# A change to a kernel

A Trainium2 kernel in raw Bass. Each change is traced through the code before it is run; then its result is given, and at the end why.

## The inputs

From the reference program:

~~~python
D_MODEL = 2048
BATCH = 1
SEQ = 256
DEPTH = 1
ATTN_WIDTH = D_MODEL // 2
ATTN_HEAD_DIM = 128
N_ATTN_HEADS = ATTN_WIDTH // ATTN_HEAD_DIM
SSM_WIDTH = D_MODEL - ATTN_WIDTH
SSM_HEAD_DIM = 64
N_SSM_HEADS = SSM_WIDTH // SSM_HEAD_DIM
N_SSM_GROUPS = 2
SSM_HEADS_PER_GROUP = N_SSM_HEADS // N_SSM_GROUPS
D_STATE = 128
SSM_CONV = 4
SSM_CHUNK = 256
SSM_CONV_CH = SSM_WIDTH + 2 * N_SSM_GROUPS * D_STATE
MOBA_BLOCK = 256
MOBA_TOPK = 3
MOBA_Q_CHUNK = 32
REL_BUCKETS = 32
REL_MAX_DIST = 128
FFN_DIM = 5632
FFN_CONV = 3
IN_COLS = 3 * ATTN_WIDTH + 2 * SSM_WIDTH + 2 * N_SSM_GROUPS * D_STATE + N_SSM_HEADS
EPS = 1e-6
D_MIX = D_MODEL
D_RWKV = D_MIX // 2
RWKV_HEAD = 64
RWKV_HEADS = D_RWKV // RWKV_HEAD
D_POOL = D_MIX - D_RWKV
POOL_WINDOWS = (2, 4, 8, 16)
N_POOL_GROUPS = len(POOL_WINDOWS)
POOL_GROUP = D_POOL // N_POOL_GROUPS
DECAY_LORA = max(32, int(round(1.8 * D_RWKV ** 0.5 / 32)) * 32)
AAA_LORA = max(32, int(round(1.8 * D_RWKV ** 0.5 / 32)) * 32)
def setup_inputs(seed=0):
    out = dict(first_inputs(seed))
    for name, value in second_inputs(seed + 1).items():
        if name != "x":
            out[name + "_2"] = value
    return out
def setup_inputs(seed=0):
    import zlib
    import numpy as np
    out = dict(_drawn_inputs(seed))
    spreads = {}
    factors = {'b_ada': 3.378,
     'norm_mix_g': 2.854,
     'attn_norm_g': 4.889,
     'conv_ssm_b': 8.0,
     'd_skip': 21.514,
     'ssm_norm_g': 4.38,
     'norm_ffn_g': 3.214,
     'conv_ffn_b': 8.0,
     'b_ada_2': 3.534,
     'w2_2': 2.808,
     'a0_2': 5.474,
     'ln_x_w_2': 5.15,
     'ln_x_b_2': 33.223,
     'pool_b_2': 21.428,
     'conv_b_2': 8.0,
     'pool_scale_2': 3.737,
     'norm2_g_2': 3.203}
    for name, (base, spread) in spreads.items():
        noise = np.random.default_rng([zlib.crc32(name.encode()), seed]).standard_normal(out[name].shape)
        drawn = base * np.exp(spread * noise) if base else spread * noise
        out[name] = jnp.asarray(drawn.astype(out[name].dtype))
    for name, factor in factors.items():
        out[name] = (out[name] * factor).astype(out[name].dtype)
    return out
~~~

## The kernel

This version passes the check below. Parts that the changes do not touch are left out, as marked.

~~~python
from contextlib import ExitStack
import numpy as np
import concourse.bass as bass
from concourse import mybir
F32 = mybir.dt.float32
F32R = mybir.dt.float32r
ALU = mybir.AluOpType
ACT = mybir.ActivationFunctionType
AX_X = mybir.AxisListType.X
P = 128
D = 2048
T = 256
KT = D // P
WIDTH = 1024
HT = WIDTH // P
# ... lines 16 to 44 left out
U_RKV = U_POOL + 8
U_OUT2 = U_RKV + 24
# ... lines 47 to 109 left out
        self.eng, self.sem, self.off, self.k = eng, sem, 0, 0
# ... lines 111 to 118 left out
def build_program(nc, a, out):
    with ExitStack() as ctx:
        def sem(name):
            return ctx.enter_context(nc.semaphore(name))
# ... lines 123 to 131 left out
        with ExitStack() as under:
            rk_a = sb(under, "rk_a", [P, 4, T])
            y_raw = sb(under, "y_raw", [P, 4, T])
            pool_raw = sb(under, "pool_raw", [P, HT, T])
        x = sb(ctx, "x", [P, KT, T])
        h_hi = sb(ctx, "h_hi", [P, KT, T], F32R)
        h_lo = sb(ctx, "h_lo", [P, KT, T], F32R)
# ... lines 139 to 183 left out
        with ExitStack() as s:
# ... lines 185 to 199 left out
            with ExitStack() as t:
                wk = [sb(t, f"wk{i}", [P, 6, T]) for i in range(2)]
                ar = [sb(t, f"ar{i}", [P, 2, T]) for i in range(2)]
# ... lines 203 to 214 left out
        x_kept = nc.dram_tensor("x_kept", [P, KT, T], F32, kind="Internal")
        scratch = nc.dram_tensor("bias_rows", [HEADS, 384], F32, kind="Internal")
        w_loaded = [sem(f"w_loaded{i}") for i in range(4)]
        ada_loaded = [sem(f"ada_loaded{i}") for i in range(2)]
        par_in, c_in, c2_in, x_in, relb_in = sem("par_in"), sem("c_in"), sem("c2_in"), sem("x_in"), sem("relb_in")
        hi_ready, lo_ready = sem("hi_ready"), sem("lo_ready")
        units_used = sem("units_used")
        act_evac, dve_evac = sem("act_evac"), sem("dve_evac")
        ada_done, mod_done, c_ready = sem("ada_done"), sem("mod_done"), sem("c_ready")
        dve_step = sem("dve_step")
        sq_ready, sq_used, var_ready, root_ready, rstd_ready = (
            sem("sq_ready"), sem("sq_used"), sem("var_ready"), sem("root_ready"), sem("rstd_ready"))
        n_t, n_hi, n_lo = sem("n_t"), sem("n_hi"), sem("n_lo")
        x_ready = sem("x_normed")
        hid_tap, hid_silu, hid_prod, hid_hi_s, hid_lo_s = (
            sem("hid_tap"), sem("hid_silu"), sem("hid_prod"), sem("hid_hi_ready"), sem("hid_lo_ready"))
        down_evac = sem("down_evac")
# ... lines 232 to 238 stand in the diff
            return t3[:, bass.ds(j, 1), :].rearrange("p a t -> p (a t)")
        def col(t2, j):
# ... lines 241 to 244 left out
        def S(name):
            if name not in made:
                made[name] = sem(name)
            return made[name]
        STATS = [16, 4, 4, 8, 16, 16, 16, 16, 16]
        sq_base = [sum(STATS[:i]) for i in range(len(STATS) + 1)]
        N_H1, N_SSM, N_ATT, N_F1, N_H2, N_POOL, N_RWKV, N_F2 = 0, 16, 24, 32, 48, 64, 72, 80
# ... lines 252 to 264 left out
        def down_order(e_next):
            first = 8 * (e_next % 2)
# ... lines 267 to 269 left out
        def _(sp):
            def load_w(u, slot, first=False):
                if not first:
                    sp.wait_ge(units_used, u - 1)
                src = a["w_stream"][bass.ds(u, 1)].rearrange("a p n -> p (a n)")
                sp.dma_start(w_raw[:, slot], src).then_inc(w_loaded[slot], 16)
            def units(u0, u1):
# ... lines 277 to 284 left out
            sp.dma_start(ada_c[:], a["c"].partition_broadcast(P)).then_inc(c_in, 16)
            def load_first_ada(q, slot, first=False):
                if not first:
                    sp.wait_ge(ada_done, q - 3)
                src = a["ada_stream"][bass.ds(q, 1)].rearrange("a p n -> p (a n)")
                sp.dma_start(w_raw[:, slot], src).then_inc(w_loaded[slot], 16)
            for q in range(4):
                load_first_ada(q, q, True)
            sp.dma_start(par[:], a["params"]).then_inc(par_in, 16)
            sp.dma_start(x[:], a["x_t"]).then_inc(x_in, 16)
            sp.dma_start(ident[:], a["consts"][:, CCOL["ident"]:CCOL["ident"] + P]).then_inc(con_in, 16)
            sp.dma_start(ones[:], a["consts"][:, CCOL["ones"]:CCOL["ones"] + P]).then_inc(con_in, 16)
            sp.dma_start(tri[:], a["consts"][:, CCOL["tri"]:CCOL["tri"] + T]).then_inc(con_in, 16)
            sp.dma_start(relb[:], a["rel_bias"]).then_inc(relb_in, 16)
# ... lines 299 to 301 left out
            for i in range(4):
                sp.wait_ge(ada_done, ADA_FIRST - 3 + i)
                load_w(i, i, True)
            units(4, U_OUT1 + 4)
            sp.wait_ge(bias_built, 1)
            sp.dma_start(scratch.ap(), bias_row[:]).then_inc(bias_out, 16)
            sp.wait_ge(bias_out, 16)
            for b in range(2):
                if b:
                    sp.wait_ge(n_lo, N_ATT)
                else:
                    sp.wait_ge(S("ssm_y"), 8)
                src = bass.AP(tensor=scratch, offset=b * 4 * 384, ap=[[1, P], [384, 4], [1, T]])
                sp.dma_start(bias[b][:], src).then_inc(bias_in[b], 16)
            units(U_OUT1 + 4, U_LORA + 4)
            sp.wait_ge(x_ready, 16)
            sp.dma_start(x_kept.ap(), x[:]).then_inc(x_out, 16)
            sp.dma_start(pool_w[:], a["pool_w_2"]).then_inc(pool_in, 16)
            sp.dma_start(recip[:].rearrange("p a t -> p (a t)"), a["consts"][:, CCOL["recip"]:CCOL["recip"] + 1024]).then_inc(pool_in, 16)
            sp.dma_start(wcon[:], a["consts"][:, CCOL["head64"]:CCOL["tri"]]).then_inc(wkv_con_in, 16)
            def load_lora_wa(i):
                src = a["lora_wa"][2 * i:2 * i + 2].rearrange("a p n -> p a n")
                sp.dma_start(lora_wa[:], src).then_inc(lora_wa_in, 16)
            def load_lora_g(i):
                src = a["lora_g"][2 * i:2 * i + 2].rearrange("a p k n -> p a k n")
                sp.dma_start(lora_g[:], src).then_inc(lora_g_in, 16)
            load_lora_g(0)
            sp.wait_ge(n_lo, N_POOL)
            sp.dma_start(scan_m[:], a["consts"][:, CCOL["scan"]:CCOL["scan"] + T]).then_inc(wkv_con_in, 16)
            load_lora_wa(0)
            u = U_LORA + 4
            for i in range(4):
                fifth = U_RKV + 6 * i + 10
# ... lines 335 to 344 stand in the diff
                if i:
                    sp.wait_ge(S("g_mm"), 2 * i)
                    load_lora_g(i)
            units(u, UNITS)
            for j in range(4):
                sp.wait_ge(x_ready, 16 + 4 * j + 4)
                sp.dma_start(out[:, 4 * j:4 * j + 4], x[:, 4 * j:4 * j + 4]).then_inc(stored, 16)
            sp.wait_ge(stored, 64)
# ... lines 353 to 375 left out
        def rkv_tile(i, n, s):
            return rkv_tiles(i, n)[:, s]
        def rkv_chunk(i, n):
            return C_RKV + 3 * i + n, U_RKV + 6 * i + 2 * n
        def beside(i):
            if i < 3:
                return [(U_RKV + 6 * (i + 1) + j, C_RKV + 3 * (i + 1) + j // 2, 8 * (j % 2), j % 2 == 0) for j in range(6)]
            return [(U_OUT2 + j, OUT2 + j, 8, True) for j in range(8)]
        def wkv_pe(pe, mm, pair, i):
            head64 = wk_const("head64", P)
            both = groups(i)
            units = beside(i)
            if i == 3:
                pe.wait_ge(n_lo, N_RWKV)
            pair(*units[0])
            pe.wait_ge(lora_wa_in, 16 * i + 16)
# ... lines 392 to 396 left out
            pair(*units[1])
            for s, g, b in both:
                pe.wait_ge(S("vc"), g + 1)
                for t in range(2):
                    last = nc.tensor.transpose(ps[:, b + 2, T + t * P:T + t * P + P], ar[s][:, 0, t * P:t * P + P], ident[:])
# ... lines 402 to 405 left out
            pair(*units[2])
            pair(*units[3])
            for s, g, b in both:
# ... lines 409 to 416 stand in the diff
                    for k, src in ((0, 5), (2, 4)):
                        for h, p in enumerate(HALVES):
                            for e, rows in enumerate(HALVES):
                                tt = slice(P * t + 64 * h, P * t + 64 * h + 64)
                                o = (4 * t + k) * 64
                                mm(ps[p, b + e, o:o + P], wk[s][rows, src, tt], ar[s][rows, :, tt], start=True, stop=True)
            for s, g, b in both:
                pe.wait_ge(S("rk_read"), g + 1)
            for s, g, b in both:
                for t in range(2):
                    for h, p in enumerate(HALVES):
                        for e, rows in enumerate(HALVES):
                            tt = slice(P * t + 64 * h, P * t + 64 * h + 64)
                            o = T + P * s + 64 * t
# ... lines 431 to 441 stand in the diff
                            last = mm(ps[p, b + 2, w * 64:w * 64 + 64], NL[p, w], inv_t[s][p, w], start=True, stop=True)
# ... lines 443 to 505 left out
            for s, g, b in both:
                pe.wait_ge(S("u"), of(i, 4, 3, s))
                for k, src, n in ((0, u_tok[s], 0), (1, tok[s][:, 2], 2)):
                    for t in range(2):
                        for h, p in enumerate(HALVES):
                            for e, rows in enumerate(HALVES):
                                last = mm(ps[rows, b + h, T + t * 64:T + t * 64 + 64], src[p, t, rows],
# ... lines 513 to 521 stand in the diff
                mm(ps[:, b + 2, 0:T], lora_g[0:32, s, 1, :], g_in[0:32, 1], start=False,
                   stop=True).then_inc(S("g_mm"), 1)
# ... lines 524 to 529 stand in the diff
            pe.nop().then_inc(units_used, 2)
            def stat(s, tiles=None, b=0):
# ... lines 532 to 537 left out
            def three(o, hi, lo, r_hi, r_lo, first, last, **kw):
                mm(o, hi, r_hi, start=first, stop=False, **kw)
                mm(o, hi, r_lo, start=False, stop=False, **kw)
                return mm(o, lo, r_hi, start=False, stop=last, **kw)
            def chunk(u0, e0, n0, kind, n_all=UNITS, i0=0):
                def body(c, par_):
                    pe.wait_ge(act_evac, c + (e0 + 1))
                    pe.wait_ge(dve_evac, c + (e0 + 1))
                    for i in range(i0, 4):
                        pe.wait_ge(lo_ready, 4 * c + (u0 + i + 1))
                        pe.wait_ge(n_lo, min(n0 + (16 if kind == "tile" else 4 * i + 4), n_all))
# ... lines 549 to 561 left out
                        else:
                            for kk in range(4):
                                k = 4 * i + kk
                                w = slice(kk * 512, kk * 512 + 512)
                                for j in range(2):
                                    o, t = ps[:, 4 * par_ + j, :], slice(j * P, j * P + P)
                                    mm(o, h_hi[:, k, t], w_h[:, w], start=k == 0, stop=False)
                                    mm(o, h_lo[:, k, t], w_h[:, w], start=False, stop=False)
                                    last = mm(o, h_hi[:, k, t], w_l[:, w], start=False, stop=k == KT - 1)
                        last.then_inc(units_used, 1)
                return body
            def down(u0, hc0, e_next, n):
                pe.wait_ge(act_evac, e_next + 2)
                pe.wait_ge(dve_evac, e_next + 2)
                def body(b, first=False):
                    for i in range(4):
# ... lines 578 to 580 left out
                        for j in range(16):
                            w = slice(j * P, j * P + P)
                            o = ps[:, j // 2, (j % 2) * T:(j % 2) * T + T]
                            last = three(o, w_h[:, w], w_l[:, w], at(hid_hi, 4 * b + i),
                                         at(hid_lo, 4 * b + i), first and i == 0 and j % 2 == 0, False,
                                         skip_group_check=True)
                        last.then_inc(units_used, 1)
                body(0, True)
                with pe.Fori(1, n // 4) as b:
                    body(b)
# ... lines 591 to 609 stand in the diff
                w_h, w_l = w_hi[:, u % 2], w_lo[:, u % 4]
                o = ps[:, (C_LORA + i // 2) % 2, (i % 2) * T:(i % 2) * T + T]
                for k in range(KT):
                    if i == 0:
                        pe.wait_ge(n_lo, N_H2 + k + 1)
                    w = slice(k * P, k * P + P)
                    last = three(o, w_h[:, w], w_l[:, w], h_hi[:, k], h_lo[:, k], k == 0, k == KT - 1)
                last.then_inc(units_used, 1)
# ... lines 618 to 622 left out
            pe.wait_ge(act_evac, OUT1 + 2)
            pe.wait_ge(dve_evac, OUT1 + 2)
# ... lines 625 to 653 left out
            pe.wait_ge(n_lo, N_ATT)
# ... lines 655 to 711 left out
            for i in range(HT // 2):
                wkv_pe(pe, mm, pair, i)
            for j in range(8):
                pair(U_OUT2 + 8 + j, OUT2 + 8 + j, 0, True, None if j else N_RWKV)
# ... lines 716 to 724 left out
            down(U_DN2B, 2 * FFN_A + FFN_B, UP2B + FFN_B, 2 * FFN_B)
            stat(8)
# ... lines 727 to 739 stand in the diff
                A(wk[s][:, 2], ps[:, b + 1, 0:T], ACT.Sigmoid, bias=pcol("a0", g)).then_inc(S("gates"), 1)
# ... lines 741 to 746 stand in the diff
                nc.scalar.copy(tok[s][:, 2], ps[:, b + 2, T:512].rearrange("p (b t) -> p b t", b=2)).then_inc(S("v_tok"), 1)
            hi_unit(units[3])
            if i < 3:
                evac(i + 1, 0)
# ... lines 751 to 760 left out
                A(wtmp[s][:, 0], wtmp[s][:, 0], ACT.Exp, scale=-EXPM05).then_inc(S("decay_exps"), 1)
            for u in units[4:6]:
# ... lines 763 to 779 stand in the diff
                    nc.scalar.copy(wtmp[s][:, 2], ps[:, b + 2, 0:T]).then_inc(S("yt"), 1)
                if m == 0:
                    for s, g, b in both:
# ... lines 783 to 788 stand in the diff
                        nc.scalar.copy(mv[s][:].rearrange("p a b v -> p (a b v)"), ps[:, b, 0:T]).then_inc(S("mv"), 1)
            for q in range(4):
                p = slice(64 * (q % 2), 64 * (q % 2) + 64)
# ... lines 792 to 803 stand in the diff
            for s, g, b in both:
                act.wait_ge(S("y_ln"), g + 1)
                A(wtmp[s][:, 1], wtmp[s][:, 1], ACT.Exp, scale=-0.5).then_inc(S("y_rsqrt"), 1)
            if i >= 2:
                for s, g, b in both:
                    act.wait_ge(n_t, N_RWKV + g + 1)
                    nc.scalar.copy(h_hi[:, g], wtmp[s][:, 2]).then_inc(n_hi, 1)
        @block.scalar
        def _(act):
            A = nc.scalar.activation
            act.nop().then_inc(act_evac, 2)
            def hi(c, i, u0):
# ... lines 816 to 819 left out
                act.wait_ge(units_used, 4 * c + (u0 + i + 1))
                nc.scalar.copy(w_hi[:, slot % 2], w_raw[:, slot]).then_inc(hi_ready, 1)
            def hi_unit(u):
                act.wait_ge(w_loaded[u % 4], 16 * (u // 4 + 1 + ADA_FIRST // 4))
                act.wait_ge(units_used, u + 1)
                nc.scalar.copy(w_hi[:, u % 2], w_raw[:, u % 4]).then_inc(hi_ready, 1)
            def chunk_done(c, u0):
                act.wait_ge(units_used, 4 * c + (u0 + 4 + 2))
            def stat(s, tiles, dst_free, down_done=None):
                act.wait_ge(n_lo, dst_free)
# ... lines 830 to 839 left out
            def norm(n0, dst, shifts):
                for k in range(len(shifts)):
                    act.wait_ge(n_t, n0 + k + 1)
                    A(h_hi[:, dst + k], tmp[:, (n0 + k) % 4], ACT.Identity, bias=shifts[k]).then_inc(n_hi, 1)
# ... lines 844 to 870 left out
            def in1_evac(c, par_):
                chunk_done(c, U_IN1)
                if c == 0:
                    act.nop().then_inc(act_evac, 1)
                elif c < 4:
# ... lines 876 to 879 left out
                    last.then_inc(act_evac, 1)
                elif c < 8:
                    j = 4 * (c - 4)
                    nc.scalar.copy(qk[:, j:j + 2], ps[:, 4 * par_:4 * par_ + 2, 0:T]).then_inc(act_evac, 1)
                elif c < 10:
                    j = 4 * (c - 8)
                    A(z_ssm[:, j:j + 4], ps[:, 4 * par_:4 * par_ + 4, 0:T], ACT.Silu).then_inc(act_evac, 1)
                else:
                    o = 512 * (c - 10)
                    nc.scalar.copy(v_tok[:, 0, o:o + 512], ps[:, 4 * par_, :]).then_inc(act_evac, 1)
            def in1_silu(c, par_):
                if 1 <= c < 4:
                    act.wait_ge(dve_evac, c + 3)
# ... lines 893 to 922 left out
            for b in range(2):
                act.wait_ge(S("probs_turned"), b + 1)
                nc.scalar.copy(prob_t[b][:], ps[:, 4 * b:4 * b + 4, 0:384]).then_inc(S("prob_t"), 1)
            for b in range(2):
                act.wait_ge(S("pv"), b + 1)
                nc.scalar.copy(qk[:, 4 * b:4 * b + 4], ps[:, 4 * b:4 * b + 4, 0:T]).then_inc(S("att_out"), 1)
# ... lines 929 to 932 left out
            def skip_evac(u0):
                def f(c, par_):
                    act.nop().then_inc(act_evac, 1)
                return (f, none, none)
            def hidden(e0, u0, hc0, par_name):
                def taps(c, par_):
# ... lines 939 to 943 left out
                    last.then_inc(act_evac, 1)
                def silu(c, par_):
                    act.wait_ge(dve_evac, c + (e0 + 3))
                    A(silu_g[:], conv_y[:, par_, 0:2], ACT.Silu).then_inc(hid_silu, 1)
                def upper(c, par_):
                    act.wait_ge(hid_prod, c + (hc0 + 1))
                    nc.scalar.copy(hid_hi[:, bass.ds(2 * c, 2)], prod[:]).then_inc(hid_hi_s, 1)
# ... lines 951 to 961 left out
            act.wait_ge(dve_evac, UP1A + 2)
# ... lines 963 to 997 left out
            def lora_evac(tiles, c):
                act.wait_ge(units_used, U_LORA + tiles[-1] + 3)
# ... lines 1000 to 1002 left out
                last.then_inc(act_evac, 1)
            def pool_evac(j):
                g, c = 3 - j, C_POOL + j
                act.wait_ge(units_used, U_POOL + 2 * j + 4)
                nc.scalar.copy(u_pool[:, 2 * g:2 * g + 2].rearrange("p a t -> p (a t)"), ps[:, c % 2, :]).then_inc(act_evac, 1)
            def rkv_evac(i, n):
                c, u = rkv_chunk(i, n)
                act.wait_ge(units_used, u + 4)
# ... lines 1011 to 1013 left out
                last.then_inc(act_evac, 1)
            act.wait_ge(S("mu1"), 1)
            hi_unit(U_LORA + 2)
            hi_unit(U_POOL)
            lora_evac((0, 1), C_LORA)
            hi_unit(U_POOL + 1)
            lora_evac((2,), C_LORA + 1)
            hi_unit(U_POOL + 2)
            act.wait_ge(dve_evac, C_LORA + 4)
# ... lines 1023 to 1025 left out
            hi_unit(U_POOL + 3)
            pool_evac(0)
            for j in range(1, 4):
                hi_unit(U_POOL + 2 * j + 2)
                hi_unit(U_POOL + 2 * j + 3)
                pool_evac(j)
            act.wait_ge(x_out, 16)
            for n in range(3):
                hi_unit(U_RKV + 2 * n + 2)
                hi_unit(U_RKV + 2 * n + 3)
# ... lines 1036 to 1041 stand in the diff
                for k in (2 * j, 2 * j + 1):
                    q = sq_base[7] + k
# ... lines 1044 to 1053 left out
        def wkv_dve(dve, steps, lo_unit, evac, add_half, ada, i):
            V = nc.vector
# ... lines 1056 to 1062 stand in the diff
                return m.unsqueeze(1).to_broadcast([P, 4, CHUNK])
            def each(f):
# ... lines 1065 to 1073 stand in the diff
            steps.settle()
            for s, g, b in both:
                tt(wtmp[s][:, 0], CS[s], LW[s], ALU.subtract).then_inc(S("cs"), 1)
            lo_unit(units[2])
            if i == 3:
                add_half(0)
# ... lines 1080 to 1082 left out
            lo_unit(units[3])
            if i < 3:
                evac(i + 1, 0)
            else:
                add_half(1)
            each(lambda s, g, b: ts(KP[s], RA[s], pcol("k_a", g), col(ka1, g), ALU.mult, ALU.add))
            each(lambda s, g, b: tt(KP[s], KP[s], rkv_tile(i, 1, s), ALU.mult))
# ... lines 1090 to 1093 left out
            for s, g, b in both:
                stt(out=wtmp[s][:, 3], in0=rkv_tile(i, 0, s), scalar=pcol("r_k", g), in1=KP[s], op0=ALU.mult,
                    op1=ALU.mult).then_inc(S("rk"), 1)
            each(lambda s, g, b: tt(BT[s], KK[s], RA[s], ALU.mult))
            lo_unit(units[4])
            if i == 3:
                add_half(2)
            for s, g, b in both:
                dve.wait_ge(S("decay_exps"), g + 1)
                dve.wait_ge(S("v_turned"), g + 1)
                stt(out=ar[s][:, 0], in0=KK[s], scalar=-1.0, in1=wtmp[s][:, 0], op0=ALU.mult, op1=ALU.mult)
                tt(ar[s][:, 1], rkv_tile(i, 0, s), wtmp[s][:, 1], ALU.mult)
                steps.add(V.tensor_copy(wc[s][:], wtmp[s][:, 1].rearrange("p (q t) -> p q t", t=CHUNK)[:, :, CHUNK - 1]))
# ... lines 1107 to 1121 stand in the diff
            for s, g, b in both:
                V.memset(state[s][:], 0.0).then_inc(S("state"), 1)
# ... lines 1124 to 1133 stand in the diff
            for s, g, b in both:
                o = T + P * s
# ... lines 1136 to 1151 left out
            for m in range(5):
                for s, g, b in both:
                    dve.wait_ge(S("doubled"), of(i, 5, m, s))
                    last = tt(inv_t[s][:], inv_t[s][:], by_chunk(ps[:, b + 1, 0:T]), ALU.add)
                    if m < 4:
                        steps.add(last)
                        steps.settle()
                        tt(by_chunk(wtmp[s][:, 0]), n_low[s][:], all4(wk_const("lev", j=m + 1)), ALU.mult).then_inc(S("n_lev"), 1)
                        dve.wait_ge(S("inv_ready"), of(i, 5, m, s))
# ... lines 1161 to 1176 stand in the diff
                    if q == 0:
                        dve.wait_ge(S("mv"), g + 1)
# ... lines 1179 to 1184 stand in the diff
                    steps.add(ts(state_w[s][:], state[s][:], wc[s][:, q:q + 1], None, ALU.mult))
                steps.settle()
# ... lines 1187 to 1193 left out
                tt(y4, y4, ps[:, b:b + 2, T:T + P].rearrange("p h (t j) -> p h t j", t=2), ALU.add).then_inc(S("y"), 1)
            for s, g, b in both:
# ... lines 1196 to 1204 stand in the diff
                              op1=ALU.mult))
            steps.settle()
            each(lambda s, g, b: stt(out=wtmp[s][:, 2], in0=wtmp[s][:, 2], scalar=pcol("ln_b", g), in1=BON[s],
                                     op0=ALU.add, op1=ALU.add))
            for s, g, b in both:
                dve.wait_ge(S("g_mm"), g + 1)
                dst = y_raw[:, g] if i < 2 else wtmp[s][:, 2]
                tt(dst, wtmp[s][:, 2], ps[:, b + 2, 0:T], ALU.mult).then_inc(n_t, 1)
            for s, g, b in both:
                dve.wait_ge(n_t, N_RWKV + g + 1)
                if i >= 2:
                    dve.wait_ge(n_hi, N_RWKV + g + 1)
                    tt(h_lo[:, g], wtmp[s][:, 2], h_hi[:, g].bitcast(F32), ALU.subtract).then_inc(n_lo, 1)
                    dve.wait_ge(n_lo, N_RWKV + g + 1)
                dve.nop().then_inc(S("wk_free"), 1)
        @block.vector
        def _(dve):
# ... lines 1222 to 1224 left out
            dve.nop().then_inc(dve_evac, 2)
            def lo(c, i, u0):
# ... lines 1227 to 1230 left out
                tt(w_lo[:, slot], w_raw[:, slot], w_hi[:, slot % 2].bitcast(F32), ALU.subtract).then_inc(lo_ready, 1)
            def lo_unit(u):
                dve.wait_ge(hi_ready, u + 1)
                tt(w_lo[:, u % 4], w_raw[:, u % 4], w_hi[:, u % 2].bitcast(F32), ALU.subtract).then_inc(lo_ready, 1)
            def chunk_done(c, u0):
                dve.wait_ge(units_used, 4 * c + (u0 + 4 + 2))
            def ada(pair, slot):
                dve.wait_ge(mod_done, pair)
                dve.wait_ge(ada_loaded[slot], 8 * pair - 8 * slot - 8 * (ADA_FIRST - 2))
                ada_sums(pair, ada_raw[:, slot])
            def ada_sums(pair, rows):
                stt(out=rows, in0=rows, scalar=1.0, in1=ada_c[:], op0=ALU.mult, op1=ALU.mult,
                    accum_out=ada_sum[:, 0:1]).then_inc(ada_done, 1)
                dve.wait_ge(ada_done, pair + 1)
                tt(col(mod, pair), ada_sum[:, 0:1], pc("b_ada", pair), ALU.add).then_inc(mod_done, 1)
            def first_ada(pair, b, slot):
                dve.wait_ge(mod_done, pair)
# ... lines 1248 to 1256 left out
            def norm(n0, s, src, gains, shifts, dst):
                for k0 in range(0, len(src), 4):
                    dve.wait_ge(n_lo, n0 + k0)
                    for k in range(k0, k0 + 4):
                        stt(out=tmp[:, (n0 + k) % 4], in0=src[k], scalar=gains[k], in1=rstd[:, s % 2], op0=ALU.mult,
                            op1=ALU.mult).then_inc(n_t, 1)
                    for k in range(k0, k0 + 4):
                        dve.wait_ge(n_hi, n0 + k + 1)
                        stt(out=h_lo[:, dst + k], in0=tmp[:, (n0 + k) % 4], scalar=shifts[k],
                            in1=h_hi[:, dst + k].bitcast(F32), op0=ALU.add, op1=ALU.subtract).then_inc(n_lo, 1)
# ... lines 1267 to 1466 left out
            def hidden(e0, hc0, par_name):
# ... lines 1468 to 1482 left out
                def rest(c, par_):
                    dve.wait_ge(hid_hi_s, c + (hc0 + 1))
                    tt(hid_lo[:, bass.ds(2 * c, 2)], prod[:], hid_hi[:, bass.ds(2 * c, 2)].bitcast(F32),
                       ALU.subtract).then_inc(hid_lo_s, 1)
                return (taps, product, rest)
            def down(u0, n, gate0, p0, pairs, e_next, done, u_next=None):
# ... lines 1489 to 1503 left out
                dve.wait_ge(units_used, u0 + n + 2)
# ... lines 1505 to 1515 left out
            dve.wait_ge(dve_evac, UP1A + 2)
# ... lines 1517 to 1551 left out
            dve.nop().then_inc(S("mu1"), 1)
# ... lines 1553 to 1560 left out
            def lora_evac(tiles, c):
                dve.wait_ge(act_evac, c + 3)
# ... lines 1563 to 1566 left out
                last.then_inc(dve_evac, 1)
            def pool_group(j):
                g, c = 3 - j, C_POOL + j
                dve.nop().then_inc(dve_evac, 1)
                dve.wait_ge(act_evac, c + 3)
# ... lines 1572 to 1579 left out
                tt(u_pool[:, k], dst[:, k], u_pool[:, k], ALU.subtract).then_inc(S("pool_means"), 1)
            def rkv_evac(i, n):
                c, u = rkv_chunk(i, n)
                dve.wait_ge(act_evac, c + 3)
                for s in range(2):
                    dst = rkv_tile(i, n, s)
                    last = stt(out=dst[:, 1:T], in0=ps[:, c % 2, s * T:s * T + T - 1], scalar=pcol("mu", 8 * n + 2 * i + s),
                               in1=dst[:, 1:T], op0=ALU.mult, op1=ALU.add)
                last.then_inc(dve_evac, 1)
            def add_half(j):
                dve.wait_ge(units_used, U_OUT2 + j + 3)
                for s in range(2):
                    k = 2 * (j % 8) + s
                    last = stt(out=x[:, k], in0=ps[:, (OUT2 + j) % 2, s * T:s * T + T],
# ... lines 1594 to 1601 stand in the diff
            lo_unit(U_LORA + 2)
            lo_unit(U_POOL)
            lora_evac((0, 1), C_LORA)
            lo_unit(U_POOL + 1)
            lora_evac((2,), C_LORA + 1)
            lo_unit(U_POOL + 2)
            next_ada(pair)
            lo_unit(U_POOL + 3)
            dve.wait_ge(pool_in, 32)
            pool_group(0)
            for j in range(1, 4):
                lo_unit(U_POOL + 2 * j + 2)
                next_ada(pair + 2 * j - 1)
                lo_unit(U_POOL + 2 * j + 3)
                pool_group(j)
                next_ada(pair + 2 * j)
            for n in range(3):
                lo_unit(U_RKV + 2 * n + 2)
                next_ada(pair + 7 + n)
                lo_unit(U_RKV + 2 * n + 3)
                rkv_evac(0, n)
                if n == 1:
                    dve.wait_ge(x_out, 16)
                    dve.wait_ge(S("pooled"), 1)
                    for k in range(HT):
                        ts(pool_raw[:, k], ps[:, 2 + k // 2, (k % 2) * T:(k % 2) * T + T], pcol("pool_b", k), pcol("pool_s", k),
                           ALU.add, ALU.mult).then_inc(n_t, 1)
            dve.wait_ge(wkv_con_in, 32)
            dve.wait_ge(n_t, N_RWKV)
            dve.nop().then_inc(S("wk_free"), 2)
# ... lines 1632 to 1637 stand in the diff
                if j < 3:
                    next_ada(WKV_ADA + 6 + j)
# ... lines 1640 to 1656 left out
        def _(pool):
# ... lines 1658 to 1668 left out
            def load_ada(pair, slot):
                pool.wait_ge(ada_done, pair - 1)
# ... lines 1671 to 1764 left out
~~~

## The check

Each version is built for the chip and then run in the instruction-level simulator with its race detector on. The run must end, and the outputs must be finite and agree with the reference within bounds. A version can fail by a data race, a semaphore race, a deadlock, NaN or inf, wrong values, a read of memory that it has not written, or a refusal by the build. The simulator fills memory that was never written with NaN and refuses most reads of bytes that still belong to an earlier tile.

## Change 1, to the kernel above

~~~diff
--- before.py
+++ after.py
@@ -232,7 +232,8 @@
         stored = sem("stored")
         con_in, wkv_con_in, pool_in = sem("con_in"), sem("wkv_con_in"), sem("pool_in")
         bias_built, bias_out, bias_in = sem("bias_built"), sem("bias_out"), [sem(f"bias_in{b}") for b in range(2)]
-        lora_wa_in, lora_g_in, x_out, x_back = sem("lora_wa_in"), sem("lora_g_in"), sem("x_out"), sem("x_back")
+        lora_wa_in, lora_g_in, x_out = sem("lora_wa_in"), sem("lora_g_in"), sem("x_out")
+        x_back = [sem(f"x_back{i}") for i in range(3)]
         def pcol(name, j=0, n=1, rows=P):
             return par[0:rows, PCOL[name] + j:PCOL[name] + j + n]
         def at(t3, j):
@@ -335,10 +336,15 @@
                 while u <= fifth:
                     load_w(u, u % 4)
                     u += 1
+                    if u == U_OUT2 + 1:
+                        sp.wait_ge(S("tilded"), 6)
+                        sp.wait_ge(x_out, 16)
+                        sp.dma_start(x[:, 0:4], x_kept[:, 0:4]).then_inc(x_back[0], 16)
                     if u == U_OUT2 + 4:
+                        sp.wait_ge(n_lo, N_RWKV)
+                        sp.dma_start(x[:, 8:16], x_kept[:, 8:16]).then_inc(x_back[2], 16)
                         sp.wait_ge(n_lo, N_RWKV + 4)
-                        sp.wait_ge(x_out, 16)
-                        sp.dma_start(x[:], x_kept.ap()).then_inc(x_back, 16)
+                        sp.dma_start(x[:, 4:8], x_kept[:, 4:8]).then_inc(x_back[1], 16)
                 if i < 3:
                     sp.wait_ge(S("lora_mm"), 2 * i + 2)
                     load_lora_wa(i + 1)
@@ -409,8 +415,6 @@
                 pe.wait_ge(S("rk"), g + 1)
                 pe.wait_ge(S("v_tok"), g + 1)
                 mm(ps[:, b + 2, 0:T], head64, wtmp[s][:, 3], start=True, stop=True).then_inc(S("rk_sum"), 1)
-            for u in units[4:]:
-                pair(*u)
             for s, g, b in both:
                 pe.wait_ge(S("tilded"), g + 1)
                 for t in range(2):
@@ -431,11 +435,16 @@
                             last = mm(ps[p, 4 + 3 * e, o:o + 64], ar[s][rows, 0, tt], wk[s][rows, 5, tt], start=True,
                                       stop=True)
             last.then_inc(S("mats_mm"), 1)
+            pair(*units[4], ks=(0, 4))
             for m in range(5):
                 for s, g, b in both:
                     NL = by_chunk(wtmp[s][:, 0])
                     if m == 0:
                         pe.wait_ge(S("low_read"), g + 1)
+                    if s and m in (1, 2):
+                        pair(*units[4], ks=(2 * m + 2, 2 * m + 4))
+                    if s and m in (3, 4) and i == 2:
+                        pair(*units[5], ks=(4 * m - 12, 4 * m - 8))
                     pe.wait_ge(S("n_lev"), of(i, 5, m, s))
                     for w in range(4):
                         for p in HALVES:
@@ -513,9 +522,13 @@
                                           mats[s][p, 2 * e + t, n, :], start=k == 0 and t == 0, stop=k == 1 and t == 1,
                                           skip_group_check=True)
                 last.then_inc(S("y_mm"), 1)
+            if i != 2:
+                pair(*units[5], ks=(0, 2))
             for s, g, b in both:
                 pe.wait_ge(S("y"), g + 1)
                 mm(ps[:, b + 1, 0:T], head64, wk[s][:, 0], start=True, stop=True).then_inc(S("y_sum"), 1)
+            if i != 2:
+                pair(*units[5], ks=(2, 4))
             pe.wait_ge(lora_g_in, 16 * i + 16)
             for s, g, b in both:
                 mm(ps[:, b + 2, 0:T], lora_g[:, s, 0, :], g_in[:, 0], start=True, stop=False)
@@ -524,6 +537,10 @@
             for s, g, b in both:
                 pe.wait_ge(S("y_sq"), g + 1)
                 mm(ps[:, b + 1, T:512], head64, wtmp[s][:, 0], start=True, stop=True).then_inc(S("y_sq_sum"), 1)
+            if i != 2:
+                pair(*units[5], ks=(4, 8))
+            for u in units[6:]:
+                pair(*u)
         @block.tensor
         def _(pe):
             mm = nc.tensor.matmul
@@ -591,19 +608,20 @@
             def opens(n):
                 pe.wait_ge(act_evac, n + 1)
                 pe.wait_ge(dve_evac, n + 1)
-            def pair(u, n, k0, first, n0=None):
-                if first:
+            def pair(u, n, k0, first, n0=None, ks=(0, 8)):
+                if first and ks[0] == 0:
                     opens(n)
                 pe.wait_ge(lo_ready, u + 1)
                 w_h, w_l = w_hi[:, u % 2], w_lo[:, u % 4]
-                for k in range(8):
+                for k in range(*ks):
                     if n0 is not None:
                         pe.wait_ge(n_lo, n0 + k + 1)
                     for j in range(2):
                         w = slice(k * 256 + j * P, k * 256 + j * P + P)
                         last = three(ps[:, n % 2, j * T:j * T + T], w_h[:, w], w_l[:, w], h_hi[:, k0 + k], h_lo[:, k0 + k],
                                      first and k == 0 and j == 0, False, skip_group_check=True)
-                last.then_inc(units_used, 1)
+                if ks[1] == 8:
+                    last.then_inc(units_used, 1)
             def lora_tile(i):
                 u = U_LORA + i
                 pe.wait_ge(lo_ready, u + 1)
@@ -727,13 +745,14 @@
         def wkv_act(act, A, hi_unit, evac, i):
             both = groups(i)
             units = [u[0] for u in beside(i)]
-            after = [u[0] for u in beside(i + 1)[:2]] if i < 3 else [U_OUT2 + 8, U_OUT2 + 9]
+            after = beside(i + 1)[0][0] if i < 3 else units[6]
+            if i:
+                hi_unit(units[1])
+                evac(i, 2)
             if i == 3:
                 act.nop().then_inc(act_evac, 16)
-            act.wait_ge(dve_evac, rkv_chunk(i, 2)[0] + 3)
             for s, g, b in both:
                 act.wait_ge(S("wk_free"), g + 1)
-                nc.scalar.copy(ar[s][:, 0], rkv_tile(i, 2, s)).then_inc(S("vc"), 1)
             for s, g, b in both:
                 act.wait_ge(S("lora_mm"), g + 1)
                 A(wk[s][:, 0], ps[:, b, 0:T], ACT.Sigmoid, bias=pcol("w0", g))
@@ -741,6 +760,9 @@
             for s, g, b in both:
                 act.wait_ge(S("kk"), g + 1)
                 A(wtmp[s][:, 3], wk[s][:, 3], ACT.Square).then_inc(S("kk_sq"), 1)
+            act.wait_ge(dve_evac, rkv_chunk(i, 2)[0] + 3)
+            for s, g, b in both:
+                nc.scalar.copy(ar[s][:, 0], rkv_tile(i, 2, s)).then_inc(S("vc"), 1)
             hi_unit(units[2])
             for s, g, b in both:
                 act.wait_ge(S("v_turned"), g + 1)
@@ -763,17 +785,6 @@
                 hi_unit(u)
             if i < 3:
                 evac(i + 1, 1)
-                evac(i + 1, 2)
-            else:
-                for u in units[6:]:
-                    hi_unit(u)
-            for u in after:
-                hi_unit(u)
-            if i == 2:
-                act.wait_ge(n_t, N_RWKV + 4)
-                act.wait_ge(units_used, U_OUT2 + 2)
-                nc.scalar.copy(h_hi[:, HT:KT], pool_raw[:]).then_inc(n_hi, 8)
-                nc.scalar.copy(h_hi[:, 0:4], y_raw[:]).then_inc(n_hi, 4)
             for m in range(5):
                 for s, g, b in both:
                     act.wait_ge(S("half"), of(i, 5, m, s))
@@ -783,6 +794,8 @@
                         act.wait_ge(S("tok_turned"), g + 1)
                         nc.scalar.copy(tok[s][:, 0:2], ps[:, b, :].rearrange("p (a b t) -> p a b t", a=2,
                                                                              b=2)).then_inc(S("tok"), 1)
+                if m == 3:
+                    hi_unit(after)
                 if m == 2:
                     for s, g, b in both:
                         act.wait_ge(S("mv_mm"), g + 1)
@@ -792,12 +805,18 @@
                 for s, g, b in both:
                     act.wait_ge(S("u_mm"), of(i, 4, q, s))
                     nc.scalar.copy(u_tok[s][p, q // 2, :], ps[p, b, P:T]).then_inc(S("u"), 1)
+            if i == 2:
+                act.wait_ge(n_t, N_RWKV + 4)
+                act.wait_ge(units_used, U_OUT2 + 2)
+                nc.scalar.copy(h_hi[:, HT:KT], pool_raw[:]).then_inc(n_hi, 8)
             for s, g, b in both:
                 act.wait_ge(S("y_mm"), g + 1)
                 nc.scalar.copy(wk[s][:, 0], ps[:, b + 2, 0:T]).then_inc(S("y_states"), 1)
             for s, g, b in both:
                 act.wait_ge(S("y_centred"), g + 1)
                 A(wtmp[s][:, 0], wk[s][:, 0], ACT.Square).then_inc(S("y_sq"), 1)
+            if i == 2:
+                nc.scalar.copy(h_hi[:, 0:4], y_raw[:]).then_inc(n_hi, 4)
             for s, g, b in both:
                 act.wait_ge(S("y_var"), g + 1)
                 A(wtmp[s][:, 1], wtmp[s][:, 1], ACT.Ln).then_inc(S("y_ln"), 1)
@@ -1036,6 +1055,8 @@
                 rkv_evac(0, n)
             for i in range(HT // 2):
                 wkv_act(act, A, hi_unit, rkv_evac, i)
+            for j in (7, 8, 9):
+                hi_unit(U_OUT2 + j)
             for j in range(8):
                 hi_unit(U_OUT2 + 10 + j)
                 act.wait_ge(dve_evac, OUT2 + 8 + j + 3)
@@ -1056,7 +1077,7 @@
             stt, ts, tt = V.scalar_tensor_tensor, V.tensor_scalar, V.tensor_tensor
             both = groups(i)
             units = [u[0] for u in beside(i)]
-            after = [u[0] for u in beside(i + 1)[:2]] if i < 3 else [U_OUT2 + 8, U_OUT2 + 9]
+            after = beside(i + 1)[0][0] if i < 3 else units[6]
             LW, CS, RA, KK, KP, BT = ([wk[s][:, j] for s in range(2)] for j in range(6))
             BON = CS
             def all4(m):
@@ -1065,9 +1086,12 @@
                 for s, g, b in both:
                     steps.add(f(s, g, b))
                 steps.settle()
-            dve.wait_ge(dve_evac, rkv_chunk(i, 2)[0] + 3)
+            dve.wait_ge(dve_evac, rkv_chunk(i, 1)[0] + 3)
             for s, g, b in both:
                 ts(KK[s], rkv_tile(i, 1, s), pcol("k_k", g), None, ALU.mult).then_inc(S("kk"), 1)
+            if i:
+                lo_unit(units[1])
+                evac(i, 2)
             for s, g, b in both:
                 dve.wait_ge(S("gates"), g + 1)
                 steps.add(V.tensor_tensor_scan(CS[s], scan_m[:], LW[s], 0.0, ALU.mult, ALU.add))
@@ -1107,15 +1131,11 @@
                 tt(BT[s], BT[s], wtmp[s][:, 2], ALU.mult)
                 dve.wait_ge(S("rk"), g + 1)
                 tt(KP[s], KP[s], wtmp[s][:, 2], ALU.mult).then_inc(S("tilded"), 1)
-            lo_unit(units[5])
             if i < 3:
                 evac(i + 1, 1)
             else:
                 add_half(3)
-                lo_unit(units[6])
-                add_half(4)
-                lo_unit(units[7])
-                add_half(5)
+            dve.wait_ge(dve_evac, rkv_chunk(i, 2)[0] + 3)
             for s, g, b in both:
                 dve.wait_ge(S("rk_sum"), g + 1)
                 tt(BON[s], ps[:, b + 2, 0:T], rkv_tile(i, 2, s), ALU.mult).then_inc(S("rk_read"), 1)
@@ -1124,10 +1144,6 @@
             if i < 3:
                 ada(WKV_ADA + 2 * i)
                 ada(WKV_ADA + 2 * i + 1)
-                evac(i + 1, 2)
-            else:
-                add_half(6)
-                add_half(7)
             def products(b):
                 return ps[:, b:b + 2, :].rearrange("p e (t k j) -> p (e t) k j", t=2, k=4)
             dve.wait_ge(S("mats_mm"), i + 1)
@@ -1161,16 +1177,10 @@
                         tt(inv[s][:], inv[s][:], by_chunk(ps[:, b + 1, T:512]), ALU.add).then_inc(S("inv_ready"), 1)
                     else:
                         last.then_inc(S("inverted"), 1)
-                if m == 0 and i == 2:
-                    dve.wait_ge(n_hi, N_POOL + 8)
-                    tt(h_lo[:, HT:KT], pool_raw[:], h_hi[:, HT:KT].bitcast(F32), ALU.subtract).then_inc(n_lo, 8)
                 if m == 1:
-                    lo_unit(after[0])
-                if m == 2 and i == 2:
-                    dve.wait_ge(n_hi, N_RWKV + 4)
-                    tt(h_lo[:, 0:4], y_raw[:], h_hi[:, 0:4].bitcast(F32), ALU.subtract).then_inc(n_lo, 4)
-                if m == 3:
-                    lo_unit(after[1])
+                    lo_unit(units[5])
+                if m == 3 and i == 3:
+                    add_half(4)
             for q in range(4):
                 p = slice(64 * (q % 2), 64 * (q % 2) + 64)
                 for s, g, b in both:
@@ -1179,6 +1189,7 @@
                     dve.wait_ge(S("rhs_mm"), of(i, 4, q, s))
                     tt(rhs[s][p], ps[p, b:b + 2, 0:64], mv[s][p, q // 2], ALU.add).then_inc(S("rhs"), 1)
                 if q == 3:
+                    lo_unit(after)
                     break
                 for s, g, b in both:
                     dve.wait_ge(S("state"), of(i, 4, q, s))
@@ -1196,9 +1207,15 @@
                 dve.wait_ge(S("y_sum"), g + 1)
                 stt(out=LW[s], in0=ps[:, b + 1, 0:T], scalar=-1.0 / 64, in1=LW[s], op0=ALU.mult,
                     op1=ALU.add).then_inc(S("y_centred"), 1)
+            if i == 2:
+                dve.wait_ge(n_hi, N_POOL + 8)
+                tt(h_lo[:, HT:KT], pool_raw[:], h_hi[:, HT:KT].bitcast(F32), ALU.subtract).then_inc(n_lo, 8)
             for s, g, b in both:
                 dve.wait_ge(S("y_sq_sum"), g + 1)
                 ts(wtmp[s][:, 1], ps[:, b + 1, T:512], 1.0 / 64, GN_EPS, ALU.mult, ALU.add).then_inc(S("y_var"), 1)
+            if i == 2:
+                dve.wait_ge(n_hi, N_RWKV + 4)
+                tt(h_lo[:, 0:4], y_raw[:], h_hi[:, 0:4].bitcast(F32), ALU.subtract).then_inc(n_lo, 4)
             for s, g, b in both:
                 dve.wait_ge(S("y_rsqrt"), g + 1)
                 steps.add(stt(out=wtmp[s][:, 2], in0=LW[s], scalar=pcol("ln_w", g), in1=wtmp[s][:, 1], op0=ALU.mult,
@@ -1594,8 +1611,8 @@
                                scalar=mod[:, MODS + GATE_M + k:MODS + GATE_M + k + 1], in1=x[:, k], op0=ALU.mult, op1=ALU.add)
                 last.then_inc(dve_evac, 1)
             def first_add(j):
-                if j == 0:
-                    dve.wait_ge(x_back, 16)
+                if j in (0, 2, 4):
+                    dve.wait_ge(x_back[j // 2], 16)
                     dve.wait_ge(mod_done, MODS + GATE_M + KT)
                 add_half(j)
             pair = 157
@@ -1632,6 +1649,9 @@
             steps.settle()
             for i in range(HT // 2):
                 wkv_dve(dve, steps, lo_unit, rkv_evac, first_add, next_ada, i)
+            for j in (5, 6, 7):
+                lo_unit(U_OUT2 + (7, 8, 9)[j - 5])
+                add_half(j)
             for j in range(8):
                 lo_unit(U_OUT2 + 10 + j)
                 add_half(8 + j)
~~~

### Trace

1. The hunks, in order.
- `x_back` becomes three semaphores.
- SP: `x` is restored in three DMAs, behind `tilded`≥6 and `x_out`, `n_lo`≥72, and `n_lo`≥76.
- PE: `units[4:]` leave their place before `tilded`. `units[4]` is split over the `m` loop. `units[5]` goes into the `m` loop (i=2) or the tail. `units[6:]` go to the end. `pair` gains `ks`.
- ACT: `hi_unit(units[1])` and `evac(i,2)` move to the head. The `vc` copy moves after `kk_sq`. `hi_unit(after)` sits at m=3. The i=2 `h_hi` copies move to the tail. Units 7, 8, 9 follow the loop.
- DVE: the matching moves, a head wait on chunk (i,1), `lo_unit(units[5])` at m=1, `lo_unit(after)` at q=3, and `add_half(5..7)` after the loop.
- `first_add` waits on `x_back[j//2]`.

2. `ks` coverage. `units[4]` runs (0,4), then m=1 gives (4,6) and m=2 gives (6,8), once each because `if s`. `units[5]` at i=2 runs m=3 (0,4) and m=4 (4,8); otherwise (0,2), (2,4), (4,8). `units_used` increments once per unit, in unit order. `start` is set only at k=0, j=0. `pair` uses banks 0 and 1; `b` comes from `groups`, which is left out, and bank `4+3e`=7 points to b=2, 5.

3. Are the counting sequences whole? Write R=`U_RKV`, O=`U_OUT2`=R+24.
- ACT hi units: the prologue ends at R+7, which is `beside(0)[1]`. Each trip then does units 1 (i>0), 2, 3, 4, 5 and `after`. At i=3 these are O+1..O+5 and O+6, followed by O+7..9 and O+10 onward. No gap.
- DVE lo units follow the same sequence.
- `add_half` runs 0..3, then 4 at m=3, 5..7 after the loop, then 8 onward.
- `act_evac` order is (i,2), (i+1,0), (i+1,1), and the +16 nop follows `evac(3,2)`.

4. Is there a cycle at the head of trip i?
- ACT `hi_unit(units[1])` needs `units_used`≥u+1, meaning unit u-2, the previous `units[5]`, is complete. PE finishes it in its previous tail, after `y_sq`, which ACT gave earlier.
- `evac(i,2)` waits for u+4 with u=R+6i+4, so unit R+6i+5, the same unit.
- PE `pair(units[0])` opens chunk c(i+1,0) and needs only c(i,1) evacuated.
- `pair(units[1])` needs DVE `lo_unit(units[1])`, which sits after `kk` and waits only on the ACT head.
- The dropped head wait for (i,2) returns before the `vc` copy, and on DVE before `BON`.
The chain is acyclic.

5. Is there a cycle in the middle?
- `pair(units[4],(0,4))` opens c(i+1,2) and needs (i+1,0) evacuated, done after `units[3]`.
- ACT `hi_unit(units[5])` needs `units[3]` complete.
- DVE `lo_unit(units[5])` at m=1 writes `w_lo` slot u%4, last used by u-4, covered through `hi_ready`.
- PE needs that lo at m=3 (i=2) or in the tail; DVE m=1 depends only on `doubled` for m=1.
- `hi_unit(after)` at m=3 needs `units[4]` complete, which happens at PE m=2, s=1. It overwrites the `w_hi` slot of `units[4]`, under that wait.
All waits are reachable.

6. Is there a cycle at the end of i=3?
- `add_half(4)` waits O+7, unit O+4, complete at m=2.
- PE unit O+5 opens with `add_half(3)` done.
- O+6 needs `add_half(4)` and its lo from q=3.
- O+7 needs `add_half(5)` and `lo_unit(O+7)`. ACT `hi_unit(O+7)` needs O+5 complete. The DVE tail needs `g_mm` and `y_sq_sum`, both issued before these pairs.
- `lo_unit(O+8)` needs O+6 complete, and `lo_unit(O+9)` needs O+7 complete, whose needs precede it on DVE.
No cycle.

7. SP placement. In the i=2 trip `fifth`=R+22, and in i=3 `fifth`=R+28=O+4. The new waits follow the loads of O and O+3.
- The load of O needs R+20 complete. `tilded`≥6 comes from DVE i=2 before any need of O+1.
- O+1 is first needed at the ACT head of i=3.
- `n_lo`≥76 is reached in the DVE i=2 tail: +8 to 72, +4 to 76. That needs the `h_hi` copies, which wait `units_used`≥O+2, unit R+23, complete at PE m=4 of i=2.
- O+4 is needed only in i=3.
SP cannot block its own suppliers.

8. What does the early restore of `x[:,0:4]` overwrite? The `under` stack closes before `x` is allocated, so `rk_a`, `y_raw` and `pool_raw` (4+4+8 tiles) lie under `x[:,0:4]`, `x[:,4:8]` and `x[:,8:16]`.
- `pool_raw`: last read by the DVE subtract that increments `n_lo` to 72, after ACT's copy via `n_hi`≥72. Closed by `sp.wait_ge(n_lo, N_RWKV)`.
- `y_raw`: closed the same way by the wait for 76.
- `rk_a`: `rkv_tiles` is left out, so which (i,n) it holds is not printed. The printed r and k reads on DVE at i=2 precede `tilded` 5 and 6. The r read `tt(ar[s][:,1], ...)` carries no increment of its own, but the later `tilded` instruction is on the same queue, which the Trainium skill's PSUM page calls strict FIFO. The `KP` product is settled by `each`. The v reads (`BON`) come after `tilded` and would be exposed only if v lay there. Four tiles fit r and k for two groups. Trip 3's r and k tiles are written during trip 2 while trip 2's are live, so the buffers alternate; `act.wait_ge(x_out,16)` before `rkv_evac(0,n)` places trip 0, hence even trips, in `rk_a`.

9. Readers of the restored `x`. `add_half(j)` touches k=2j and 2j+1. j=0, 1 use `x_back[0]`; j=2, 3 use `x_back[1]`; j=4 at m=3 waits `x_back[2]`. The bare `add_half(5..7)` follow on DVE after that wait. Each semaphore has one DMA and a wait for 16.

10. Moved `h_hi`/`h_lo` writes. `h_hi[:,8:16]` and `h_hi[:,0:4]` are read by PE up to unit R+23; ACT waits `units_used`≥O+2 before the first copy, and the second copy follows it. `h_lo` writes follow `n_hi`≥72 and ≥76.
- ACT increments `n_hi` +8, +4, then +1 for g=4: 72, 76, 77, against a wait of `N_RWKV+g+1`=77.
- DVE increments `n_lo` +8, +4, +1, +1 in the same order.
- `n_t`≥76 is met in trip 1.
- PE reads `h[8:16]` at i=3 after `n_lo`≥72.

11. The moved `vc` copy into `ar[s][:,0]` still follows the `wk_free` waits. The later DVE write there waits `v_turned`. DVE `evac(i,2)` waits `act_evac`, and the bank reopens only through `opens`. The head wait now covers chunk (i,1), which is what `KK` reads. The tile that `evac(i,2)` writes was last read in earlier trips, and it is now written later than before. No new operand or allocation appears beyond two semaphores.

12. Weighing. No cycle, count mismatch or unordered access follows from the printed lines. The riskiest new access is the DMA into `x[:,0:4]` over `rk_a`, closed by `sp.wait_ge(S("tilded"), 6)` for the printed r and k reads. The remaining risk is a data race there. The forecast is a pass.

Verdict before the run: it passes the check (chance of passing: 72 in 100).

### Result

The version failed with a semaphore race.

~~~text
SemaphoreRace: DVE (I-16716) waits for semaphore $114 act_evac >= 58, which can be met by Activation (I-12891) (incremented it to 58) and also by Activation (I-12892) (incremented it to 74): on hardware the wait may pass after either.
~~~

## Trying a fix

DVE's wait for `act_evac` >= 58 is the one in `evac(3, 2)`, `c + 3`. Activation I-12891 is the last copy of its own `evac(3, 2)`, which brings the count to 58. I-12892 is `act.nop().then_inc(act_evac, 16)`, 58 + 16 = 74. The change moved `evac(i, 2)` to the head, directly before this nop; formerly it ended in the middle of trip 2. A nop runs on the sequencer and does not wait for the copy to complete, so 57 + 16 can pass the wait early. PE's `opens` before `units[1]` is exposed likewise. The nop has to be ordered after the counted 58. The wait for `dve_evac` before the `vc` copy supplies that, since DVE increments it only after its own `act_evac` wait.

~~~diff
--- before.py
+++ after.py
@@ -750,6 +750,4 @@
                 hi_unit(units[1])
                 evac(i, 2)
-            if i == 3:
-                act.nop().then_inc(act_evac, 16)
             for s, g, b in both:
                 act.wait_ge(S("wk_free"), g + 1)
@@ -762,4 +760,6 @@
                 A(wtmp[s][:, 3], wk[s][:, 3], ACT.Square).then_inc(S("kk_sq"), 1)
             act.wait_ge(dve_evac, rkv_chunk(i, 2)[0] + 3)
+            if i == 3:
+                act.nop().then_inc(act_evac, 16)
             for s, g, b in both:
                 nc.scalar.copy(ar[s][:, 0], rkv_tile(i, 2, s)).then_inc(S("vc"), 1)
~~~

The nop now follows a wait that DVE can meet only after seeing `act_evac` at 58, so no wait for 58 or less can be met by it. At i=3 PE needs 57 and 58 for `units[0]` and `units[1]`; 59 is first needed at `units[2]`, behind `vc`, which ACT gives after the nop. No new cycle arises and the total stays 74. A left-out line, or the early restore over `rk_a`, may still hide another fault. Chance of passing: 80 in 100.

The patched version passed the check.

The run confirms that the `nop` behind `act.wait_ge(dve_evac, rkv_chunk(i, 2)[0] + 3)` closes the fault and that no second one shows in the check; the patched version was not run on a chip. It is a cure and keeps the change: PE reaches `units[2]` only after `vc` anyway. "the last copy" and PE's counts 57 to 59 are likely readings, since ScalarE's evacuation body and `OUT2` are left out.

## Why change 1 failed

For a wait for at least a count, an increment that the wait did not count is safe when ordered after the wait or after the increments it counted. "The nop has to be ordered after the counted 58" is therefore too strict: an order after the waits for 58 would also do. The Trainium skill's page "PSUM — Partial Sum Buffer" says a `nop` waits only for dispatch.

A chip can be harmed: the `stt` on `dst` could start while ScalarE's left-out evacuation likely still writes `dst`.

Before the change, ScalarE's trip-2 wait on `S("y_centred")` could pass only after VectorE's `evac(i + 1, 2)` and its wait for 58, so the `nop` at the head of trip 3 was ordered after both.

The trace in hindsight. Step 3 visited the place and closed it on program order: "the +16 nop follows `evac(3,2)`". It assumed that the increments land in that order, and it did not ask which waits on `act_evac` were still open when the `nop` fired. Step 11 then relied on it: "DVE `evac(i,2)` waits `act_evac`", which at `i == 3` does not prove that ScalarE finished. Step 12's "No cycle, count mismatch or unordered access follows from the printed lines" is false for the same reason: the unordered `nop` stands in printed lines.

The diff adds `evac(i, 2)` directly above the unchanged `if i == 3:` and its `nop`, with no wait between them, and `rkv_evac` prints the wait for `c + 3`. Checking the neighbours of the added call would have shown the fault.

Step 4 says PE finishes the previous `units[5]` "in its previous tail". For trip 3's head it finishes at m=4 of trip 2, as step 7 says.

The trace named no second fault. The `x[:, 0:4]` restore that it ranked riskiest stands unchanged in the patched version, which passed; that settles nothing about the chip.

To carry over. When a move puts an engine instruction that increments a counting semaphore just ahead of a `nop` that increments the same semaphore, check that the `nop` is ordered after every wait meant for the first increment, or after the increments which that wait counts. Program order on the queue does not give that order.
